# A change to a kernel

A Trainium2 kernel in Tile for eight cores. Each change is traced through the code before it is run; then its result is given, and at the end why.

## The inputs

From the reference program:

~~~python
D_MODEL = 1024
BATCH = 1
SEQ = 512
DEPTH = 2
MIX_WIDTH = D_MODEL
DIFF_HEADS = 4
DIFF_D = D_MODEL // 16
DIFF_DV = 2 * DIFF_D
GLA_HEADS = 4
GLA_DV = D_MODEL // 8
GLA_DK = GLA_DV // 2
GLA_GATE_RANK = 16
GLA_GATE_NORMALIZER = 16.0
GLA_CHUNK = 64
PEER_HEADS = 8
PEER_N_KEYS = 128
PEER_N_EXPERTS = PEER_N_KEYS * PEER_N_KEYS
PEER_D_KEY = 256
PEER_TOPK = 16
PEER_TOKEN_BLOCK = 128
ATTN_Q_BLOCK = 128
RMS_EPS = 1e-6
IN_SIZES = (
    DIFF_HEADS * 2 * DIFF_D,
    DIFF_HEADS * 2 * DIFF_D,
    DIFF_HEADS * DIFF_DV,
    GLA_HEADS * GLA_DK,
    GLA_HEADS * GLA_DK,
    GLA_HEADS * GLA_DV,
    GLA_HEADS * GLA_DV,
    GLA_GATE_RANK,
)
IN_COLS = sum(IN_SIZES)
kernel_name = "hymba_diffattn_gla_peer"
_drawn_inputs = setup_float32
def setup_float32(seed: int = 0) -> dict:
    key = jax.random.key(0)
    ks = jax.random.split(key, 20)
    def nrm(k, shape, scale):
        return jax.random.normal(k, shape, jnp.float32) * scale
    return {
        "x": nrm(ks[0], (BATCH, SEQ, D_MODEL), 1.0),
        "attn_norm_w": 1.0 + nrm(ks[1], (DEPTH, D_MODEL), 0.02),
        "w_in": nrm(ks[2], (DEPTH, D_MODEL, IN_COLS), D_MODEL ** -0.5),
        "diff_q_norm_w": 1.0 + nrm(ks[3], (DEPTH, DIFF_D), 0.02),
        "diff_k_norm_w": 1.0 + nrm(ks[4], (DEPTH, DIFF_D), 0.02),
        "lambda_q1": nrm(ks[5], (DEPTH, DIFF_D), 0.1),
        "lambda_k1": nrm(ks[6], (DEPTH, DIFF_D), 0.1),
        "lambda_q2": nrm(ks[7], (DEPTH, DIFF_D), 0.1),
        "lambda_k2": nrm(ks[8], (DEPTH, DIFF_D), 0.1),
        "diff_out_norm_w": 1.0 + nrm(ks[9], (DEPTH, DIFF_DV), 0.02),
        "gla_gate_w2": nrm(ks[10], (DEPTH, GLA_GATE_RANK, GLA_HEADS * GLA_DK), GLA_GATE_RANK ** -0.5),
        "gla_gate_b": nrm(ks[11], (DEPTH, GLA_HEADS * GLA_DK), 0.01),
        "gla_out_norm_w": 1.0 + nrm(ks[12], (DEPTH, GLA_DV), 0.02),
        "w_out": nrm(ks[13], (DEPTH, MIX_WIDTH, D_MODEL), MIX_WIDTH ** -0.5),
        "ffn_norm_w": 1.0 + nrm(ks[14], (DEPTH, D_MODEL), 0.02),
        "peer_w_q": nrm(ks[15], (DEPTH, D_MODEL, PEER_HEADS * PEER_D_KEY), D_MODEL ** -0.5),
        "peer_sub_keys": nrm(ks[16], (DEPTH, PEER_HEADS, 2, PEER_N_KEYS, PEER_D_KEY // 2),
                             (PEER_D_KEY // 2) ** -0.5),
        "peer_u": nrm(ks[17], (DEPTH, PEER_N_EXPERTS, D_MODEL), D_MODEL ** -0.5),
        "peer_v": nrm(ks[18], (DEPTH, PEER_N_EXPERTS, D_MODEL), PEER_HEADS ** -0.5),
    }
def setup_float32(seed=0):
    import zlib
    import numpy as np
    out = dict(_drawn_inputs(seed))
    spreads = {}
    factors = {'gla_gate_b': 4.12}
    for name, (base, spread) in spreads.items():
        noise = np.random.default_rng([zlib.crc32(name.encode()), seed]).standard_normal(out[name].shape)
        drawn = base * np.exp(spread * noise) if base else spread * noise
        out[name] = __import__('jax').numpy.asarray(drawn.astype(out[name].dtype))
    for name, factor in factors.items():
        out[name] = (out[name] * factor).astype(out[name].dtype)
    return out
def setup_inputs():
    return {k: jnp.asarray(v).astype(jnp.bfloat16) for k, v in setup_float32(0).items()}
~~~

## The kernel

This version passes the check below. Parts that the changes do not touch are left out, as marked.

~~~python
import math
import ml_dtypes
import numpy as np
import concourse.bass as bass
from concourse import mybir
F32 = mybir.dt.float32
BF = mybir.dt.bfloat16
HF = mybir.dt.float16
I32 = mybir.dt.int32
ALU = mybir.AluOpType
AF = mybir.ActivationFunctionType
AX = mybir.AxisListType
GROUPS = [list(range(8))]
EPS = 1e-6
NEG = -30000.0
AXES = ("core_a", "core_b", "hbm")
def input_shard_spec():
    return {
        "x": (None, AXES, None),
        "peer_u": (None, AXES, None),
        "peer_v": (None, AXES, None),
    }
class Region:
    def __init__(self, pool, base, size):
        self.pool, self.base, self.size, self.cur = pool, base, size, 0
    def t(self, shape, dtype, name):
        n = int(np.prod(shape[1:])) * mybir.dt.size(dtype)
        n = (n + 31) // 32 * 32
        off = self.cur
        self.cur += n
        assert self.cur <= self.size, (name, self.cur, self.size)
        return self.pool.tile(list(shape), dtype, name=name, tag=name, offset=self.base + off)
    def reset(self):
        self.cur = 0
# ... lines 35 to 37 left out
    same = (p[:, None] // 64) == (f[None, :] // 64)
# ... lines 39 to 59 left out
def kernel(tc, ins, outs):
# ... lines 61 to 63 left out
    V, S, P, T = nc.vector, nc.scalar, nc.gpsimd, nc.tensor
    with tc.sbuf_pool(name="sb", bufs=1) as sb, tc.psum_pool(name="ps", bufs=1) as pp:
        W0, X0, U0, V0, ST0, SK0, H0, M0 = 0, 49408, 98560, 131328, 164096, 172288, 176384, 184576
        misc = Region(sb, M0, 212800 - M0)
        vreg = Region(sb, V0, 32768)
        wreg = Region(sb, W0, 49408)
        cnt = [0]
        def bank(name, dt=F32, n=512):
            cnt[0] += 1
            return pp.tile([128, n], dt, name=f"{name}_{cnt[0]}", tag="b", bufs=6)
        def trbank():
            cnt[0] += 1
            return pp.tile([128, 1024], BF, name=f"tr_{cnt[0]}", tag="tr", bufs=2)
        cf = misc.t([128, 392], F32, "cf")
        cb = misc.t([128, 448], HF, "cb")
        idb = misc.t([128, 128], BF, "idb")
# ... lines 80 to 84 left out
        ident, dbase, iota, glam = cb[:, 0:128], cb[:, 128:192], cb[:, 192:320], cb[:, 320:448]
# ... lines 86 to 88 left out
        xT = misc.t([128, 8, 64], F32, "xT")
        hT = misc.t([128, 8, 64], HF, "hT")
        vecT = misc.t([128, 40], F32, "vecT")
# ... lines 92 to 100 left out
        kdblk = misc.t([128, 2, 128], HF, "kdblk")
        pb = misc.t([128, 2, 8, 64], HF, "pb")
        xw = misc.t([128, 8, 64], F32, "xw")
        sq = misc.t([128, 512], BF, "sq")
        rstd = misc.t([128, 64], F32, "rstd")
        xb = misc.t([128, 4, 128], BF, "xb")
        nwt = misc.t([128, 2, 64], F32, "nwt")
        nw2 = misc.t([128, 2, 16], F32, "nw2")
        blk1 = misc.t([128, 128], BF, "blk1")
        V.memset(blk1[:], 0.0)
        for h in range(2):
            V.memset(blk1[h * 64 : h * 64 + 64, h * 64 : h * 64 + 64], 1.0)
        RB, RC, RS = -3.3344031459193815, 4.997372951929578, 7.0914054661253605
        def rsqrt(y, x, scale, tmp):
            n = y.shape[-1]
            a, t = tmp[:, 0, 0:n], tmp[:, 1, 0:n]
            V.tensor_scalar(a, x, scale * RS, EPS * RS, ALU.mult, ALU.add)
            V.tensor_scalar(y.bitcast(I32), a.bitcast(I32), -0.5, 1597463007.0, ALU.mult, ALU.add)
            V.tensor_tensor(t, y, y, ALU.mult)
# ... lines 120 to 123 left out
        SYNC = mybir.DependencyInfo(mybir.DependencyClass.Sync, mybir.DependencyReason.DATA)
        NOSYNC = mybir.DependencyInfo(mybir.DependencyClass.NoSync, mybir.DependencyReason.DATA)
        def load(out, in_, after=None, lim=1300000):
# ... lines 127 to 129 left out
            for j, m in reversed(queue):
                left -= m
                if left < 0:
                    tc.add_manual_dep(i.ins, j.ins.name, SYNC, reason="bounded loads")
                    break
            if after is not None:
                tc.add_manual_dep(i.ins, after.ins.name, SYNC, reason="load after")
            queue.append((i, n))
        def follow(i, j):
            tc.add_manual_dep(i.ins, j.ins.name, NOSYNC, reason="order")
# ... lines 140 to 161 left out
        v_t = [None, None]
        skT = [None, None]
        uT = [None, None]
        def load_w_in(l, after=None, cut=8):
            w = sb.tile([128, 8, 1536], BF, name=f"w_a{l}", tag=f"w_a{l}", offset=W0)
            w2 = sb.tile([128, 8, 1536], BF, name=f"w_b{l}", tag=f"w_b{l}", offset=W0 + 24576)
# ... lines 168 to 172 left out
        def load_w_b(l, ks, after):
            for k in ks:
                load(w_in[l][1][:, k, :], ins["w_in"][l, k * 128 : (k + 1) * 128, 1536:3072], after)
        def load_w_o(l, ks=range(0, 8, 2), after=None):
            if w_o[l] is None:
                w_o[l] = sb.tile([128, 8, 1024], BF, name=f"w_o{l}", tag=f"w_o{l}", offset=X0 + 32768)
            w = w_o[l]
            for k in ks:
                load(w[:, k : k + 2, :], ins["w_out"][l, k * 128 : (k + 2) * 128, :].rearrange("(a p) c -> p a c", p=128), after)
        def load_w_q(l, after=None):
            w = sb.tile([128, 8, 2048], BF, name=f"w_q{l}", tag=f"w_q{l}", offset=X0)
            w_q[l] = w
            for k in range(8):
                load(w[:, k, :], ins["peer_w_q"][l, k * 128 : (k + 1) * 128, :], after, 2600000)
        def load_v(l, after=None):
            w = sb.tile([128, 16, 1024], BF, name=f"v{l}", tag=f"v{l}", offset=V0)
            v_t[l] = w
            for k in range(0, 16, 2):
                load(w[:, k : k + 2, :], ins["peer_v"][l, k * 128 : (k + 2) * 128, :].rearrange("(a p) c -> p a c", p=128), after)
        sks = [None, None]
        us = [None, None]
        def load_sk(l, after=None):
            sks[l] = []
            for half in range(2):
                st = sb.tile([128, 8, 128], BF, name=f"skn{l}{half}", tag=f"skn{l}{half}", offset=ST0 + half * 2048)
                load(st[:], ins["peer_sub_keys"][l, half * 4 : half * 4 + 4].rearrange("h c k d -> k (h c) d"), after)
                sks[l].append(st)
        def tr_sk(l, after):
            t = sb.tile([128, 16, 128], BF, name=f"skT{l}", tag=f"skT{l}", offset=SK0)
            skT[l] = t
            for half in range(2):
                ps = trbank()
                for i in range(8):
                    follow(T.transpose(ps[:, i * 128 : (i + 1) * 128], sks[l][half][:, i, :], idb[:]), after)
                S.copy(t[:, half * 8 : half * 8 + 8, :].rearrange("p a b -> p (a b)"), ps[:])
        def load_u(l, after=None):
            us[l] = [sb.tile([128, 1024], BF, name=f"un{l}{b}", tag=f"un{l}{b}", offset=U0 + b * 2048) for b in range(16)]
            for b in range(16):
                load(us[l][b][:], ins["peer_u"][l, b * 128 : (b + 1) * 128, :], after, 2600000 if l == 0 and b < 2 else 1300000)
        def tr_u(l, bs, after, wide=False, dve=True):
            for b in bs:
                ps = pp.tile([128, 1024], BF, name=f"trw{l}_{b}", tag="b", bufs=6) if wide else trbank()
                for i in range(8):
                    j = T.transpose(ps[:, i * 128 : (i + 1) * 128], us[l][b][:, i * 128 : (i + 1) * 128], idb[:])
                    if after is not None:
                        follow(j, after)
                anchors["tr"] = j
                dst, src = us[l][b][:], ps[:]
                if b % 2 == 0 and dve is not False:
                    j = V.tensor_copy(dst, src)
                    if dve is not True:
                        follow(j, dve)
                else:
                    S.copy(dst, src)
# ... lines 227 to 247 left out
        def small_sums(after):
            for h in range(2):
                follow(V.tensor_copy(pf2[:, h * 8 : h * 8 + 8], pf[:]), after)
            follow(V.tensor_tensor(lamp[:, 0], lamv[:, 0], lamv[:, 1], ALU.mult), after)
            follow(V.tensor_tensor(lamp[:, 1], lamv[:, 2], lamv[:, 3], ALU.mult), after)
            V.tensor_reduce(lams[:], lamp[:].rearrange("p a l d -> p (a l) d"), AX.X, ALU.add)
            for l in range(2):
                follow(V.tensor_scalar(wbc[:, l, :], wbc[:, l, :], 1.0 - lam_init(l), None, ALU.mult), after)
                follow(V.tensor_scalar(wbc[:, 2 + l, :], wbc[:, 2 + l, :], 0.5, None, ALU.mult), after)
        def lambdas(after):
            follow(S.activation(lame[:], lams[:], AF.Exp), after)
            for l in range(2):
                V.tensor_tensor(lams[:, l : l + 1], lame[:, l : l + 1], lame[:, 2 + l : 3 + l], ALU.subtract)
                V.tensor_scalar(lams[:, l : l + 1], lams[:, l : l + 1], lam_init(l), None, ALU.add)
                V.scalar_tensor_tensor(coef[:, l : l + 1], lams[:, l : l + 1], cf[:, 259:260], cf[:, 258:259], ALU.mult, ALU.add)
        ps = bank("vec")
        T.matmul(ps[:, 0:40], rows[:, :], idb[0:40, 0:40], start=True, stop=True)
        V.tensor_copy(vecT[:], ps[:, 0:40])
        V.scalar_tensor_tensor(qkw[:], vecT[:, 32:34], 0.125, vecT[:, 34:36], ALU.mult, ALU.mult)
        ps = trbank()
        for k in range(8):
            T.transpose(ps[:, k * 64 : (k + 1) * 64], xn[:, k * 128 : (k + 1) * 128], idb[0:64, 0:64])
        V.tensor_copy(xT[:].rearrange("p a b -> p (a b)"), ps[:, 0:512])
        def lam_init(l):
            return 0.8 - 0.6 * math.exp(-0.3 * l)
        anchors = {}
        def norm_piece(wcol, q, ps):
            xs = xT[:, q * 2 : q * 2 + 2, :]
            V.tensor_tensor(xw[:, q * 2 : q * 2 + 2, :], xs, vecT[:, wcol + q * 2 : wcol + q * 2 + 2].unsqueeze(2).broadcast_to([128, 2, 64]), ALU.mult)
            anchors["sq"] = S.activation(sq[:, q * 128 : q * 128 + 128], xs.rearrange("p a b -> p (a b)"), AF.Square)
            for k in range(2 * q, 2 * q + 2):
                anchors["nrm"] = T.matmul(ps[:, 0:64], ones, sq[:, k * 64 : (k + 1) * 64], start=(k == 0), stop=(k == 7))
        def warm(n, after):
            cnt[0] += 1
            t = pp.tile([128, 512], F32, name=f"warm_{cnt[0]}", tag="tr", bufs=2)
            for _ in range(n):
                follow(T.matmul(t[:, 0:128], ident, ident, start=True, stop=True), after)
        def norm_end(ps):
            rsqrt(rstd[:], ps[:, 0:64], 1.0 / 1024, nwt)
            for q in range(2):
                anchors["hT"] = V.tensor_tensor(hT[:, q * 4 : q * 4 + 4, :], xw[:, q * 4 : q * 4 + 4, :], rstd[:].unsqueeze(1).broadcast_to([128, 4, 64]), ALU.mult)
        def norm(wcol):
            V.tensor_tensor(xw[:], xT[:], vecT[:, wcol : wcol + 8].unsqueeze(2).broadcast_to([128, 8, 64]), ALU.mult)
            anchors["sq"] = S.activation(sq[:], xT[:].rearrange("p a b -> p (a b)"), AF.Square)
            ps = bank("nrm")
            for k in range(8):
                T.matmul(ps[:, 0:64], ones, sq[:, k * 64 : (k + 1) * 64], start=(k == 0), stop=(k == 7))
            norm_end(ps)
        def attention(l, after_tp, after_pay, fill):
            vreg.reset()
            L = f"_{l}"
            w, w2 = w_in[l]
            kT = vreg.t([128, 8, 256], HF, "kT" + L)
            vU = vreg.t([128, 8, 258], F32, "vU" + L)
            vUh = vU[:].bitcast(HF)
            payk = vreg.t([128, 256], HF, "payk" + L)
            payv = vreg.t([128, 258], F32, "payv" + L)
            payh = payv[:].bitcast(HF)
            sqb = vreg.t([128, 512], BF, "sqb" + L)
            nk = vreg.t([128, 3, 256], F32, "nk" + L)
            vg = vreg.t([128, 2, 128], HF, "vg" + L)
            gE = vreg.t([128, 384], F32, "gE" + L)
            gt = vreg.t([128, 128], F32, "gt" + L)
            kiT = vreg.t([128, 128], F32, "kiT" + L)
            sg = nk[:, 0:2, :]
            gs = vreg.t([128, 256], F32, "gs" + L)
            pr = [vreg.t([128, 512], HF, f"pr{i}" + L) for i in range(4)]
            dd = [vreg.t([128, 64], HF, f"dd{i}" + L) for i in range(4)]
            mix = vreg.t([128, 4, 128], HF, "mix" + L)
            mixT = vreg.t([128, 4, 128], HF, "mixT" + L)
# ... lines 318 to 321 left out
            qs = sb.tile([128, 8, 2, 64], HF, name="qs" + L, tag="qs" + L, offset=W0)
# ... lines 323 to 325 left out
            def pe(i):
                if order[0] is not None:
                    follow(i, order[0])
                order[0] = i
# ... lines 330 to 333 left out
            lr, bT = (pp.tile([128, 512], F32, name=n + L, tag="tr", bufs=2) for n in ("lr", "bT"))
            def mm_kq(a, ks):
                for k in ks:
                    for i in range(4):
                        c = (512, 0)[a] + ((i % 2) * 2 + i // 2) * 128
                        pe(T.matmul(kq[a][:, i * 64 : i * 64 + 64], w[:, k, c : c + 128], hT[:, k, :], start=(k == 0 and i == 0), stop=(k == 7 and i == 3)))
            def mm_v(ks):
                for k in ks:
                    for h in range(2):
                        pe(T.matmul(bV[hs[h], 0:256], hT[:, k, :], w[:, k, 1024 + h * 256 : 1280 + h * 256], start=(k == 0), stop=(k == 7)))
            def mm_lr(ks):
                for k in ks:
                    pe(T.matmul(lr[0:16, 0:64], wlr[:, l, k, :], hT[:, k, :], start=(k == 0), stop=(k == 7)))
            def mm_g(ks):
                for k in ks:
                    for h in range(2):
                        pe(T.matmul(bG[hs[h], 0:128], hT[:, k, :], w2[:, k, 256 + h * 128 : 384 + h * 128], start=(k == 0), stop=False))
                    for h in range(2):
                        pe(T.matmul(bG[hs[h], 128:384], hT[:, k, :], w2[:, k, 512 + h * 256 : 768 + h * 256], start=False, stop=(k == 7)))
            def mm_t(ks):
                for k in ks:
                    for n, c in ((0, 0), (1, 256)):
                        for h in range(2):
                            pe(T.matmul(bT[:, n * 128 + h * 64 : n * 128 + h * 64 + 64], w2[:, k, c + h * 128 : c + h * 128 + 128], hT[:, k, :],
                                        start=(k == 0 and n == 0 and h == 0), stop=(k == 7 and n == 1 and h == 1)))
            i_q = [None]
            def norm_kq(a):
                c_ = slice(a * 256, a * 256 + 256)
                S.activation(sqb[:, c_], kq[a][:, 0:256], AF.Square)
                pe(T.matmul(ss[a][:, 0:256], blk1[:], sqb[:, c_], start=True, stop=True))
                rsqrt(nk[:, 2, :], ss[a][:, 0:256], 1.0 / 64, nk)
                if a == 0:
                    i_pk = V.tensor_tensor(payk[:], kq[a][:, 0:256], nk[:, 2, :], ALU.mult)
                    if fill is not None:
                        fill(i_pk)
                else:
                    for m in range(2):
                        s_ = hs[m]
                        i_q[0] = V.scalar_tensor_tensor(qblk[s_, :, m * 64 : m * 64 + 64], kq[a][s_, 0:256].rearrange("p (g t) -> p g t", g=4), qkw[s_, l : l + 1],
                                               nk[s_, 2, :].rearrange("p (g t) -> p g t", g=4), ALU.mult, ALU.mult)
            def gates():
                S.copy(lrT[0:16, :], lr[0:16, 0:64])
                gg = bank("gg")
                for h in range(2):
                    pe(T.matmul(gg[hs[h], 0:128], lrT[:, :], w2a[:, l, h * 128 : h * 128 + 128], start=True, stop=True))
                if l == 1:
                    follow(S.activation(st[:, 60:61], st[:, 61:62], AF.Softplus), anchors["sq"])
                i_sp = S.activation(gt[:], gg[:, 0:128], AF.Softplus, scale=-1.0)
                S.activation(st[:, 62:63], gt[:, 0:1], AF.Exp, scale=-1.0)
                return gg, i_sp
            def sums(gg):
                pe(T.matmul(gg[:, 256:384], cf[:, 128:256], gt[:], start=True, stop=True))
                pe(T.matmul(gg[:, 384:386], gt[:], cf[:, 256:258], start=True, stop=True))
                pe(T.matmul(gg[:, 128:256], gt[:], cf[:, 0:128], start=True, stop=True))
            def payload(gg):
                S.activation(gE[:, 0:128], gg[:, 256:384], AF.Exp)
                V.tensor_copy(vg[:].rearrange("p a b -> p (a b)"), bG[:, 128:384])
                for h in range(2):
                    V.tensor_tensor(kdblk[hs[h], h, :], bG[hs[h], 0:128], gE[hs[h], 0:128], ALU.mult)
                V.tensor_copy(payv[:, 256:258], gg[:, 384:386])
                ub = bank("ub")
                for h in range(2):
                    for p in range(2):
                        T.matmul(ub[hs[p], h * 128 : h * 128 + 128], kdblk[:, h, p * 64 : p * 64 + 64], vg[:, p, :], start=True, stop=True)
                return V.tensor_copy(payh[:, 256:512], ub[:, 0:256])
            sc = []
            def scores():
                for i in range(4):
                    s_ = bank("sc")
                    pe(T.matmul(s_[:], ident, maskadd[:], start=True, stop=False))
                    sc.append(s_)
                for i in range(4):
                    pe(T.matmul(sc[i][:].rearrange("p (r t) -> p r t", r=8), qblk[:, i, :], kT[:, :, i * 64 : i * 64 + 64], start=False, stop=True))
                i_sc = order[0]
                if l == 0:
                    lambdas(i_sp)
                for i in range(4):
                    V.tensor_reduce(st[:, 16 + i : 17 + i], sc[i][:], AX.X, ALU.max, negate=True)
                    S.activation(pr[i][:], sc[i][:], AF.Exp, bias=st[:, 16 + i : 17 + i], accum_out=st[:, 20 + i : 21 + i])
                    V.reciprocal(st[:, 24 + i : 25 + i], st[:, 20 + i : 21 + i])
                    V.tensor_scalar(dd[i][:], dbase, st[:, 24 + i : 25 + i], coef[:, l : l + 1], ALU.mult, ALU.mult)
                return i_sc
            if l == 0:
                for k in range(8):
# ... lines 418 to 421 left out
                mm_lr(range(8))
                norm_kq(1)
                gg, i_sp = gates()
                S.copy(payh[:, 0:256], bV[:, 0:256])
                small_sums(i_q[0])
                mm_g(range(3))
                mm_t(range(3))
                sums(gg)
            else:
                mm_kq(0, range(8))
# ... lines 432 to 435 left out
                mm_v(range(8))
                norm_kq(1)
                gg, i_sp = gates()
                S.copy(payh[:, 0:256], bV[:, 0:256])
                mm_g(range(8))
                sums(gg)
                i_pay = payload(gg)
                mm_t(range(8))
            with tc.collective(replica_groups=GROUPS, shared_outs=[kT[:], vU[:]], sems=2) as cc:
                inc1 = cc.remote_dma_broadcast_einops(kT[:], payk[:], remote_sem=cc.sems[0], repeat="R p f -> S p R f")
                cc.wait_inc(cc.sems[0], inc1, acquire=[kT[:]])
                if l == 0:
                    for k in range(3, 6):
                        mm_g([k])
                        mm_t([k])
                    i_sc = scores()
                    for k in range(6, 8):
                        mm_g([k])
                    i_pay = payload(gg)
                    for k in range(6, 8):
                        mm_t([k])
                inc2 = cc.remote_dma_broadcast_einops(vU[:], payv[:], remote_sem=cc.sems[1], repeat="R p f -> S p R f")
                cc.wait_inc(cc.sems[1], inc2, acquire=[vU[:]])
            if l == 1:
                i_sc = scores()
            after_pay(i_pay)
            bO = pp.tile([128, 512], F32, name="bO" + L, tag="tr", bufs=2)
            S.activation(gE[:, 128:256], gg[:, 128:256], AF.Exp)
            S.activation(gE[:, 256:384], gg[:, 128:256], AF.Exp, scale=-1.0)
            V.scalar_tensor_tensor(qd32[:], bT[:, 0:128], 0.125, gE[:, 128:256], ALU.mult, ALU.mult)
            V.tensor_tensor(kiT[:], bT[:, 128:256], gE[:, 256:384], ALU.mult)
            S.copy(qd16[:], qd32[:])
            at = [bank("at") for _ in range(2)]
            for h in range(2):
                for p in range(2):
                    follow(T.matmul(at[p][hs[h], 0:64], kiT[hs[p], hs[h]], qd32[hs[p], hs[h]], start=True, stop=True), i_sc)
            for h in range(2):
                for p in range(2):
# ... lines 474 to 477 left out
            for k in range(8):
                for h in range(2):
                    i_go = T.matmul(bO[hs[h], 0:256], hT[:, k, :], w2[:, k, 1024 + h * 256 : 1280 + h * 256], start=(k == 0), stop=(k == 7))
                    follow(i_go, i_sc)
            anchors["post"] = i_go
            go = bO[:, 0:256]
            S.activation(sg[:, 0, :], go, AF.Tanh, scale=0.5)
            V.scalar_tensor_tensor(sg[:, 1, :], sg[:, 0, :], 1.0, go, ALU.add, ALU.mult)
            V.tensor_tensor(gs[:].rearrange("p (a e) -> p a e", a=2), sg[:, 1, :].rearrange("p (a e) -> p a e", a=2),
                            wbc[:, 2 + l, :].unsqueeze(1).broadcast_to([128, 2, 128]), ALU.mult)
            bl = vU[:, :, 256:258].rearrange("p r h -> p h r")
            bm, cs, c2, c3 = (cm[:, n, :].rearrange("p (h r) -> p h r", h=2) for n in range(4))
            V.tensor_tensor(bm, bl, pf[:].unsqueeze(1).broadcast_to([128, 2, 8]), ALU.mult)
            V.tensor_tensor_scan(cm[:, 1, :], rst[:], cm[:, 0, :], 0.0, ALU.mult, ALU.add)
            V.tensor_tensor(c2, cs, cs[:, :, 7:8].broadcast_to([128, 2, 8]), ALU.subtract)
            S.activation(c3, c2, AF.Exp, scale=-1.0)
            V.tensor_tensor(cd[:].rearrange("p h r c -> p (h r) c"), cm[:, 3, :].unsqueeze(2).broadcast_to([128, 16, 2]), pf2[:].unsqueeze(2).broadcast_to([128, 16, 2]), ALU.mult)
            def gla_inter():
                for h in range(2):
                    V.tensor_tensor(qs[:, :, h, :].rearrange("p m (a c) -> p m a c", c=2), qd16[:, hs[h]].rearrange("p (a c) -> p a c", c=2).unsqueeze(1).broadcast_to([128, 8, 32, 2]),
                                    cd[:, h, :, :].unsqueeze(2).broadcast_to([128, 8, 32, 2]), ALU.mult)
                for m in range(8):
                    for p in range(2):
                        for h in range(2):
                            T.matmul(og[p][hs[h], 0:128], qs[hs[p], m, h, :],
                                     vUh[hs[p], m, 256 + h * 128 : 384 + h * 128], start=False, stop=(m == 7))
            od = bank("od")
            for p in range(2):
                ap = bank("aT")
                apv = ap[:].rearrange("p (r q) -> p r q", r=8)
                for r in range(8):
                    for h in range(2):
                        i = p * 2 + h
                        T.matmul(apv[hs[h], r, :], pr[i][:, r * 64 : r * 64 + 64], dd[i][:], start=True, stop=True)
                if p == 0:
                    V.tensor_copy(pb[:, p], apv)
                else:
                    S.copy(pb[:, p], apv)
                if p == 0:
                    gla_inter()
            for p in range(2):
                for r in range(8):
                    for h in range(2):
                        i_od = T.matmul(od[hs[h], p * 128 : (p + 1) * 128], pb[hs[h], p, r, :], vUh[hs[h], r, p * 128 : 128 + p * 128], start=(r == 0), stop=(r == 7))
            xf = xT[:].rearrange("p a b -> p (a b)")
            warm(16, i_od)
            os = [t[:, 0:128] for t in og] + [od[:, p * 128 : p * 128 + 128] for p in range(2)]
            for i in range(4):
                S.activation(sqs[:], os[i], AF.Square, accum_out=st[:, 32 + i : 33 + i])
            rsqrt(st[:, 36:40], st[:, 32:36], 1.0 / 128, nw2)
            tm = [bank("tm", HF, 1024) for _ in range(2)]
            po = bank("po")
            for i in range(4):
                a, p = 1 - i // 2, i % 2
                gate = gs[:, p * 128 : (p + 1) * 128] if a else wbc[:, l, :]
                V.scalar_tensor_tensor(mix[:, a * 2 + p, :], os[i], st[:, 36 + i : 37 + i], gate, ALU.mult, ALU.mult)
                T.transpose(tm[a][:, p * 128 : (p + 1) * 128], mix[:, a * 2 + p, :], ident)
# ... lines 535 to 540 left out
            for a in (1, 0):
                for d in range(8):
                    for p in range(2):
                        for h in range(2):
                            i_po = T.matmul(po[:, d * 64 : (d + 1) * 64], w_o[l][:, a * 4 + h * 2 + p, d * 128 : (d + 1) * 128], mixT[:, a * 2 + p, h * 64 : h * 64 + 64],
                                            start=(a == 1 and d == 0 and p == 0 and h == 0), stop=(a == 0 and d == 7 and p == 1 and h == 1))
            warm(8, i_po)
            ps = bank("nrm")
            for q in range(4):
                xs = xf[:, q * 128 : q * 128 + 128]
                V.tensor_tensor(xs, xs, po[:, q * 128 : q * 128 + 128], ALU.add)
            for q in range(4):
                norm_piece(16 + l * 8, q, ps)
            norm_end(ps)
            if after_tp is not None:
                after_tp(anchors["post"])
            return i_po
        def peer(l, after_se, after_g, pre_u, last):
            L = f"_{l}"
            wreg.reset()
            oh = [[wreg.t([128, 16, 128], HF, f"oh{j}{i}" + L) for i in range(3)] for j in range(2)]
            wreg.cur = 32768
            hall = sb.tile([128, 8, 8, 64], HF, name="hall" + L, tag="hall" + L, offset=H0)
            act = sb.tile([128, 16, 512], HF, name="act" + L, tag="act" + L, offset=X0)
            grecv = sb.tile([128, 4, 8, 256], HF, name="gr" + L, tag="gr" + L, offset=X0 + 16384)
            gsend = sb.tile([128, 4, 8, 256], HF, name="gsd" + L, tag="gsd" + L, offset=X0 + 32768)
            ysend = sb.tile([128, 4, 8, 128], HF, name="ysd" + L, tag="ysd" + L, offset=X0 + 16384)
            yrecv = sb.tile([128, 4, 8, 128], HF, name="yr" + L, tag="yr" + L, offset=X0 + 24576)
            qT = wreg.t([128, 16, 64], HF, "qT" + L)
            se = wreg.t([128, 8, 128], F32, "se" + L)
            s2 = wreg.t([128, 2, 128], F32, "s2" + L)
            mm = wreg.t([128, 8, 16], F32, "mm" + L)
            ic = wreg.t([128, 8, 16], I32, "ic" + L)
            cand = wreg.t([128, 4, 50], F32, "cand" + L)
            code = wreg.t([128, 4, 50], I32, "code" + L)
            cd2 = wreg.t([128, 2, 50], F32, "cd2" + L)
            bst = wreg.t([128, 4, 16], F32, "bst" + L)
            pst = wreg.t([128, 4, 16], F32, "pst" + L)
            pk = wreg.t([128, 4, 50], F32, "pk" + L)
            ex = wreg.t([128, 4, 50], F32, "ex" + L)
# ... lines 581 to 584 left out
            with tc.collective(replica_groups=GROUPS, shared_outs=[hall[:]], sems=1) as cc:
                inc = cc.remote_dma_broadcast_einops(hall[:].rearrange("p r k t -> p r (k t)"), hT[:].rearrange("p k t -> p (k t)"),
                                                     remote_sem=cc.sems[0], repeat="R p f -> S p R f")
                cc.wait_inc(cc.sems[0], inc, acquire=[hall[:]])
            EARLY = 6
            def dense(es):
# ... lines 591 to 634 left out
            for a0, na, nb in ((0, 1, 16), (1, 1, 8), (2, 1, 5), (3, 1, 4), (4, 1, 3), (5, 3, 2), (8, 8, 1)):
                n = na * nb
                for dst, src, op in ((cand, mv, ALU.add), (code, iv, ALU.bitwise_or)):
                    d = dst[:, :, off : off + n]
                    A_, B_ = src[:, :, 0, a0 : a0 + na], src[:, :, 1, 0:nb]
# ... lines 640 to 681 left out
            with tc.collective(replica_groups=GROUPS, shared_outs=[grecv[:]], sems=4) as cc:
                for q in range(4):
# ... lines 684 to 695 left out
                    inc = cc.remote_dma_broadcast_einops(grecv[:, q], gsend[:, q], remote_sem=cc.sems[q], rearrange="R p S f -> S p R f")
                    cc.wait_inc(cc.sems[q], inc, acquire=[grecv[:, q]])
                    dense([9 + q])
            dense(range(13, 16))
            for e in range(16):
                av = act[:, e, :].rearrange("p (r q t) -> p r q t", r=8, q=4)
                i_w = V.tensor_tensor(av, av, grecv[:, :, :, e * 16 : e * 16 + 16].rearrange("p q r t -> p r q t"), ALU.mult)
                if e == 0:
                    i_w0 = i_w
            after_g(i_w0)
            nps = pp.tile([128, 512], F32, name=f"nps{l}", tag="tr", bufs=2) if not last else None
            def finish(q, after):
                pz = bank("pz")
                for r in range(8):
                    i = T.matmul(pz[:, 0:128], ident, yrecv[:, q, r, :], start=(r == 0), stop=(r == 7))
                    if after is not None:
                        follow(i, after)
                anchors[l] = i
                xs = xT[:, q * 2 : q * 2 + 2, :].rearrange("p a b -> p (a b)")
                if not last:
                    V.tensor_tensor(xs, xs, pz[:, 0:128], ALU.add)
                    return
                V.tensor_tensor(xb[:, q, :], xs, pz[:, 0:128], ALU.add)
                po = bank("pout")
                for b in range(2):
                    T.matmul(po[b * 64 : b * 64 + 64, 0:128], xb[:, q, b * 64 : b * 64 + 64], idb[:], start=True, stop=True)
                V.tensor_copy(yo[:, q, :], po[:, 0:128])
            if last:
                yo = sb.tile([128, 4, 128], BF, name="yo", tag="yo", offset=H0)
                yall = sb.tile([128, 4, 8, 128], BF, name="yall", tag="yall", offset=W0)
            with tc.collective(replica_groups=GROUPS, shared_outs=[yrecv[:]] + ([yall[:]] if last else []), sems=8 if last else 4) as cc:
                def out_piece(q, after):
                    finish(q, after)
                    if last:
                        cc.remote_dma_broadcast_einops(yall[:, q], yo[:, q, :], remote_sem=cc.sems[4 + q], repeat="R p f -> S p R f")
                    else:
                        norm_piece((l + 1) * 8, q, nps)
                for q in range(4):
                    for d in range(2):
                        py = bank("py")
                        db = q * 2 + d
                        for e in range(16):
                            i_v = anchors["py"] = T.matmul(py[:], v_t[l][:, e, db * 128 : (db + 1) * 128], act[:, e, :], start=(e == 0), stop=(e == 15))
                        dst = ysend[:, q, :, d * 64 : d * 64 + 64]
                        src = py[:].rearrange("p (r t) -> p r t", r=8)
                        S.copy(dst, src)
                        if d == 0:
                            i_d0 = i_v
                    inc = cc.remote_dma_broadcast_einops(yrecv[:, q], ysend[:, q], remote_sem=cc.sems[q], rearrange="R p S f -> S p R f")
                    if q > 0:
                        cc.wait_inc(cc.sems[q - 1], inc, acquire=[yrecv[:, q - 1]])
                        out_piece(q - 1, i_d0)
                if not last:
                    tr_u(1, range(6), i_v, wide=True)
                cc.wait_inc(cc.sems[3], inc, acquire=[yrecv[:, 3]])
                out_piece(3, None)
                if last:
                    for q in range(4):
                        cc.wait_inc(cc.sems[4 + q], 16, acquire=[yall[:, q]])
            if last:
                for q in range(4):
                    for b in range(2):
                        c = q * 256 + b * 128
                        eng = nc.sync if b == 0 else nc.scalar
                        eng.dma_start(out=out[0, :, c : c + 128].rearrange("(r t) c -> t r c", r=8), in_=yall[b * 64 : b * 64 + 64, q])
            else:
                norm_end(nps)
            return i_v
        def after_key0(i):
            load_w_b(0, range(5, 8), i)
            load_w_o(0)
        def after_pay0(i):
            load_sk(0)
            load_w_q(0)
            load_u(0)
# ... lines 771 to 774 left out
        def after_g0(i):
            load_w_in(1, i)
            load_u(1)
        peer(0, lambda i: load_v(0, i), after_g0, lambda e, i: tr_u(0, [e + 2] if e < 14 else [], i, dve=False), False)
        load_sk(1, anchors["hT"])
        load_w_o(1, after=anchors["hT"])
        tr_u(1, range(6, 8), anchors["nrm"], dve=False)
        warm(8, anchors["tr"])
        attention(1, None, lambda i: load_w_q(1, i), None)
        tr_sk(1, anchors["nrm"])
        tr_u(1, [8], anchors["nrm"], dve=False)
        peer(1, lambda i: load_v(1, i), lambda i: None, lambda e, i: tr_u(1, [e + 9] if e < 7 else [], i, dve=False), True)
~~~

## The check

Each version is built for the chip and then run in the instruction-level simulator with its race detector on. The run must end, and the outputs must be finite and agree with the reference within bounds. A version can fail by a data race, a semaphore race, a deadlock, NaN or inf, wrong values, a read of memory that it has not written, or a refusal by the build. The simulator fills memory that was never written with NaN and refuses most reads of bytes that still belong to an earlier tile. Tile gives a tile its slot at its first write; tiles of one tag take their slots in the order in which the code first writes them, while other ready work may be reordered; a deadlock over slots is found when the kernel is built.

## Change 1, to the kernel above

~~~diff
--- before.py
+++ after.py
@@ -103,7 +103,8 @@
         xw = misc.t([128, 8, 64], F32, "xw")
         sq = misc.t([128, 512], BF, "sq")
         rstd = misc.t([128, 64], F32, "rstd")
-        xb = misc.t([128, 4, 128], BF, "xb")
+        xb = misc.t([128, 512], BF, "xb")
+        ysum = misc.t([128, 128], F32, "ysum")
         nwt = misc.t([128, 2, 64], F32, "nwt")
         nw2 = misc.t([128, 2, 16], F32, "nw2")
         blk1 = misc.t([128, 128], BF, "blk1")
@@ -271,11 +272,11 @@
         def lam_init(l):
             return 0.8 - 0.6 * math.exp(-0.3 * l)
         anchors = {}
-        def norm_piece(wcol, q, ps):
-            xs = xT[:, q * 2 : q * 2 + 2, :]
-            V.tensor_tensor(xw[:, q * 2 : q * 2 + 2, :], xs, vecT[:, wcol + q * 2 : wcol + q * 2 + 2].unsqueeze(2).broadcast_to([128, 2, 64]), ALU.mult)
-            anchors["sq"] = S.activation(sq[:, q * 128 : q * 128 + 128], xs.rearrange("p a b -> p (a b)"), AF.Square)
-            for k in range(2 * q, 2 * q + 2):
+        def norm_piece(wcol, k0, n, ps):
+            xs = xT[:, k0 : k0 + n, :]
+            V.tensor_tensor(xw[:, k0 : k0 + n, :], xs, vecT[:, wcol + k0 : wcol + k0 + n].unsqueeze(2).broadcast_to([128, n, 64]), ALU.mult)
+            anchors["sq"] = S.activation(sq[:, k0 * 64 : (k0 + n) * 64], xs.rearrange("p a b -> p (a b)"), AF.Square)
+            for k in range(k0, k0 + n):
                 anchors["nrm"] = T.matmul(ps[:, 0:64], ones, sq[:, k * 64 : (k + 1) * 64], start=(k == 0), stop=(k == 7))
         def warm(n, after):
             cnt[0] += 1
@@ -298,11 +299,13 @@
             L = f"_{l}"
             w, w2 = w_in[l]
             kT = vreg.t([128, 8, 256], HF, "kT" + L)
-            vU = vreg.t([128, 8, 258], F32, "vU" + L)
-            vUh = vU[:].bitcast(HF)
+            vA = vreg.t([128, 8, 256], HF, "vA" + L)
+            Uf = vreg.t([128, 8, 130], F32, "Uf" + L)
+            U = Uf[:].bitcast(HF)
             payk = vreg.t([128, 256], HF, "payk" + L)
-            payv = vreg.t([128, 258], F32, "payv" + L)
-            payh = payv[:].bitcast(HF)
+            payv = vreg.t([128, 256], HF, "payv" + L)
+            payu = vreg.t([128, 130], F32, "payu" + L)
+            payh = payu[:].bitcast(HF)
             sqb = vreg.t([128, 512], BF, "sqb" + L)
             nk = vreg.t([128, 3, 256], F32, "nk" + L)
             vg = vreg.t([128, 2, 128], HF, "vg" + L)
@@ -390,12 +393,12 @@
                 V.tensor_copy(vg[:].rearrange("p a b -> p (a b)"), bG[:, 128:384])
                 for h in range(2):
                     V.tensor_tensor(kdblk[hs[h], h, :], bG[hs[h], 0:128], gE[hs[h], 0:128], ALU.mult)
-                V.tensor_copy(payv[:, 256:258], gg[:, 384:386])
+                V.tensor_copy(payu[:, 128:130], gg[:, 384:386])
                 ub = bank("ub")
                 for h in range(2):
                     for p in range(2):
                         T.matmul(ub[hs[p], h * 128 : h * 128 + 128], kdblk[:, h, p * 64 : p * 64 + 64], vg[:, p, :], start=True, stop=True)
-                return V.tensor_copy(payh[:, 256:512], ub[:, 0:256])
+                return V.tensor_copy(payh[:, 0:256], ub[:, 0:256])
             sc = []
             def scores():
                 for i in range(4):
@@ -422,7 +425,7 @@
                 mm_lr(range(8))
                 norm_kq(1)
                 gg, i_sp = gates()
-                S.copy(payh[:, 0:256], bV[:, 0:256])
+                S.copy(payv[:], bV[:, 0:256])
                 small_sums(i_q[0])
                 mm_g(range(3))
                 mm_t(range(3))
@@ -436,28 +439,31 @@
                 mm_v(range(8))
                 norm_kq(1)
                 gg, i_sp = gates()
-                S.copy(payh[:, 0:256], bV[:, 0:256])
+                S.copy(payv[:], bV[:, 0:256])
                 mm_g(range(8))
                 sums(gg)
                 i_pay = payload(gg)
                 mm_t(range(8))
-            with tc.collective(replica_groups=GROUPS, shared_outs=[kT[:], vU[:]], sems=2) as cc:
+            with tc.collective(replica_groups=GROUPS, shared_outs=[kT[:], vA[:], Uf[:]], sems=3) as cc:
                 inc1 = cc.remote_dma_broadcast_einops(kT[:], payk[:], remote_sem=cc.sems[0], repeat="R p f -> S p R f")
+                inc2 = cc.remote_dma_broadcast_einops(vA[:], payv[:], remote_sem=cc.sems[1], repeat="R p f -> S p R f")
                 cc.wait_inc(cc.sems[0], inc1, acquire=[kT[:]])
                 if l == 0:
-                    for k in range(3, 6):
+                    for k in range(3, 5):
                         mm_g([k])
                         mm_t([k])
                     i_sc = scores()
-                    for k in range(6, 8):
+                    for k in range(5, 8):
                         mm_g([k])
                     i_pay = payload(gg)
-                    for k in range(6, 8):
+                    for k in range(5, 8):
                         mm_t([k])
-                inc2 = cc.remote_dma_broadcast_einops(vU[:], payv[:], remote_sem=cc.sems[1], repeat="R p f -> S p R f")
-                cc.wait_inc(cc.sems[1], inc2, acquire=[vU[:]])
+                inc3 = cc.remote_dma_broadcast_einops(Uf[:], payu[:], remote_sem=cc.sems[2], repeat="R p f -> S p R f")
+                cc.wait_inc(cc.sems[1], inc2, acquire=[vA[:]])
+                cc.wait_inc(cc.sems[2], inc3, acquire=[Uf[:]])
             if l == 1:
                 i_sc = scores()
+                tr_u(1, [8], i_sc, dve=False)
             after_pay(i_pay)
             bO = pp.tile([128, 512], F32, name="bO" + L, tag="tr", bufs=2)
             S.activation(gE[:, 128:256], gg[:, 128:256], AF.Exp)
@@ -485,7 +491,7 @@
             V.scalar_tensor_tensor(sg[:, 1, :], sg[:, 0, :], 1.0, go, ALU.add, ALU.mult)
             V.tensor_tensor(gs[:].rearrange("p (a e) -> p a e", a=2), sg[:, 1, :].rearrange("p (a e) -> p a e", a=2),
                             wbc[:, 2 + l, :].unsqueeze(1).broadcast_to([128, 2, 128]), ALU.mult)
-            bl = vU[:, :, 256:258].rearrange("p r h -> p h r")
+            bl = Uf[:, :, 128:130].rearrange("p r h -> p h r")
             bm, cs, c2, c3 = (cm[:, n, :].rearrange("p (h r) -> p h r", h=2) for n in range(4))
             V.tensor_tensor(bm, bl, pf[:].unsqueeze(1).broadcast_to([128, 2, 8]), ALU.mult)
             V.tensor_tensor_scan(cm[:, 1, :], rst[:], cm[:, 0, :], 0.0, ALU.mult, ALU.add)
@@ -500,7 +506,7 @@
                     for p in range(2):
                         for h in range(2):
                             T.matmul(og[p][hs[h], 0:128], qs[hs[p], m, h, :],
-                                     vUh[hs[p], m, 256 + h * 128 : 384 + h * 128], start=False, stop=(m == 7))
+                                     U[hs[p], m, h * 128 : 128 + h * 128], start=False, stop=(m == 7))
             od = bank("od")
             for p in range(2):
                 ap = bank("aT")
@@ -508,7 +514,7 @@
                 for r in range(8):
                     for h in range(2):
                         i = p * 2 + h
-                        T.matmul(apv[hs[h], r, :], pr[i][:, r * 64 : r * 64 + 64], dd[i][:], start=True, stop=True)
+                        i_at = T.matmul(apv[hs[h], r, :], pr[i][:, r * 64 : r * 64 + 64], dd[i][:], start=True, stop=True)
                 if p == 0:
                     V.tensor_copy(pb[:, p], apv)
                 else:
@@ -518,9 +524,13 @@
             for p in range(2):
                 for r in range(8):
                     for h in range(2):
-                        i_od = T.matmul(od[hs[h], p * 128 : (p + 1) * 128], pb[hs[h], p, r, :], vUh[hs[h], r, p * 128 : 128 + p * 128], start=(r == 0), stop=(r == 7))
+                        i_od = T.matmul(od[hs[h], p * 128 : (p + 1) * 128], pb[hs[h], p, r, :], vA[hs[h], r, p * 128 : 128 + p * 128], start=(r == 0), stop=(r == 7))
             xf = xT[:].rearrange("p a b -> p (a b)")
-            warm(16, i_od)
+            if l == 0:
+                warm(20, i_od)
+            else:
+                tr_u(1, range(9, 11), i_od, dve=False)
+                warm(3, anchors["tr"])
             os = [t[:, 0:128] for t in og] + [od[:, p * 128 : p * 128 + 128] for p in range(2)]
             for i in range(4):
                 S.activation(sqs[:], os[i], AF.Square, accum_out=st[:, 32 + i : 33 + i])
@@ -550,7 +560,7 @@
                 xs = xf[:, q * 128 : q * 128 + 128]
                 V.tensor_tensor(xs, xs, po[:, q * 128 : q * 128 + 128], ALU.add)
             for q in range(4):
-                norm_piece(16 + l * 8, q, ps)
+                norm_piece(16 + l * 8, 2 * q, 2, ps)
             norm_end(ps)
             if after_tp is not None:
                 after_tp(anchors["post"])
@@ -564,8 +574,8 @@
             act = sb.tile([128, 16, 512], HF, name="act" + L, tag="act" + L, offset=X0)
             grecv = sb.tile([128, 4, 8, 256], HF, name="gr" + L, tag="gr" + L, offset=X0 + 16384)
             gsend = sb.tile([128, 4, 8, 256], HF, name="gsd" + L, tag="gsd" + L, offset=X0 + 32768)
-            ysend = sb.tile([128, 4, 8, 128], HF, name="ysd" + L, tag="ysd" + L, offset=X0 + 16384)
-            yrecv = sb.tile([128, 4, 8, 128], HF, name="yr" + L, tag="yr" + L, offset=X0 + 24576)
+            ysend = sb.tile([128, 4096], HF, name="ysd" + L, tag="ysd" + L, offset=X0 + 16384)
+            yrecv = sb.tile([128, 4096], HF, name="yr" + L, tag="yr" + L, offset=X0 + 24576)
             qT = wreg.t([128, 16, 64], HF, "qT" + L)
             se = wreg.t([128, 8, 128], F32, "se" + L)
             s2 = wreg.t([128, 2, 128], F32, "s2" + L)
@@ -704,60 +714,73 @@
                     i_w0 = i_w
             after_g(i_w0)
             nps = pp.tile([128, 512], F32, name=f"nps{l}", tag="tr", bufs=2) if not last else None
-            def finish(q, after):
-                pz = bank("pz")
-                for r in range(8):
-                    i = T.matmul(pz[:, 0:128], ident, yrecv[:, q, r, :], start=(r == 0), stop=(r == 7))
+            pieces = [(0, 2), (2, 2), (4, 2), (6, 1), (7, 1)]
+            NP = len(pieces)
+            def part(t, i, m):
+                k0, n = pieces[i]
+                return t[:, k0 * m : (k0 + n) * m]
+            def ex(t, i):
+                return part(t, i, 512).rearrange("p (s f) -> p s f", s=8)
+            def finish(i, after):
+                k0, n = pieces[i]
+                xs = xT[:, k0 : k0 + n, :].rearrange("p a b -> p (a b)")
+                y = ex(yrecv, i)
+                if i < NP - 1:
+                    V.tensor_reduce(ysum[:, 0 : n * 64], y.rearrange("p s f -> p f s"), AX.X, ALU.add)
+                    pz = ysum
+                else:
+                    pz = bank("pz")
+                    for r in range(8):
+                        j = T.matmul(pz[:, 0 : n * 64], ident, y[:, r, :], start=(r == 0), stop=(r == 7))
+                    anchors[l] = j
+                if not last:
+                    V.tensor_tensor(xs, xs, pz[:, 0 : n * 64], ALU.add)
+                    return
+                xbs = part(xb, i, 64)
+                V.tensor_tensor(xbs, xs, pz[:, 0 : n * 64], ALU.add)
+                po = bank("pout")
+                for b in range(n):
+                    j = T.matmul(po[b * 64 : b * 64 + 64, 0:128], xbs[:, b * 64 : b * 64 + 64], idb[:], start=True, stop=True)
                     if after is not None:
-                        follow(i, after)
-                anchors[l] = i
-                xs = xT[:, q * 2 : q * 2 + 2, :].rearrange("p a b -> p (a b)")
-                if not last:
-                    V.tensor_tensor(xs, xs, pz[:, 0:128], ALU.add)
-                    return
-                V.tensor_tensor(xb[:, q, :], xs, pz[:, 0:128], ALU.add)
-                po = bank("pout")
-                for b in range(2):
-                    T.matmul(po[b * 64 : b * 64 + 64, 0:128], xb[:, q, b * 64 : b * 64 + 64], idb[:], start=True, stop=True)
-                V.tensor_copy(yo[:, q, :], po[:, 0:128])
+                        follow(j, after)
+                V.tensor_copy(yo[0 : n * 64, i, :], po[0 : n * 64, 0:128])
             if last:
-                yo = sb.tile([128, 4, 128], BF, name="yo", tag="yo", offset=H0)
-                yall = sb.tile([128, 4, 8, 128], BF, name="yall", tag="yall", offset=W0)
-            with tc.collective(replica_groups=GROUPS, shared_outs=[yrecv[:]] + ([yall[:]] if last else []), sems=8 if last else 4) as cc:
-                def out_piece(q, after):
-                    finish(q, after)
+                yo = sb.tile([128, NP, 128], BF, name="yo", tag="yo", offset=H0)
+                yall = sb.tile([128, NP, 8, 128], BF, name="yall", tag="yall", offset=W0)
+            with tc.collective(replica_groups=GROUPS, shared_outs=[yrecv[:]] + ([yall[:]] if last else []), sems=2 * NP if last else NP) as cc:
+                def out_piece(i, after):
+                    k0, n = pieces[i]
+                    finish(i, after)
                     if last:
-                        cc.remote_dma_broadcast_einops(yall[:, q], yo[:, q, :], remote_sem=cc.sems[4 + q], repeat="R p f -> S p R f")
+                        cc.remote_dma_broadcast_einops(yall[0 : n * 64, i], yo[0 : n * 64, i, :], remote_sem=cc.sems[NP + i], repeat="R p f -> S p R f")
                     else:
-                        norm_piece((l + 1) * 8, q, nps)
-                for q in range(4):
-                    for d in range(2):
+                        norm_piece((l + 1) * 8, k0, n, nps)
+                for i, (k0, n) in enumerate(pieces):
+                    for d in range(n):
                         py = bank("py")
-                        db = q * 2 + d
+                        db = k0 + d
                         for e in range(16):
-                            i_v = anchors["py"] = T.matmul(py[:], v_t[l][:, e, db * 128 : (db + 1) * 128], act[:, e, :], start=(e == 0), stop=(e == 15))
-                        dst = ysend[:, q, :, d * 64 : d * 64 + 64]
-                        src = py[:].rearrange("p (r t) -> p r t", r=8)
-                        S.copy(dst, src)
+                            i_v = T.matmul(py[:], v_t[l][:, e, db * 128 : (db + 1) * 128], act[:, e, :], start=(e == 0), stop=(e == 15))
+                        S.copy(ex(ysend, i)[:, :, d * 64 : d * 64 + 64], py[:].rearrange("p (r t) -> p r t", r=8))
                         if d == 0:
                             i_d0 = i_v
-                    inc = cc.remote_dma_broadcast_einops(yrecv[:, q], ysend[:, q], remote_sem=cc.sems[q], rearrange="R p S f -> S p R f")
-                    if q > 0:
-                        cc.wait_inc(cc.sems[q - 1], inc, acquire=[yrecv[:, q - 1]])
-                        out_piece(q - 1, i_d0)
+                    inc = cc.remote_dma_broadcast_einops(ex(yrecv, i), ex(ysend, i), remote_sem=cc.sems[i], rearrange="R p S f -> S p R f")
+                    if i > 0:
+                        cc.wait_inc(cc.sems[i - 1], inc, acquire=[ex(yrecv, i - 1)])
+                        out_piece(i - 1, i_d0)
                 if not last:
                     tr_u(1, range(6), i_v, wide=True)
-                cc.wait_inc(cc.sems[3], inc, acquire=[yrecv[:, 3]])
-                out_piece(3, None)
+                cc.wait_inc(cc.sems[NP - 1], inc, acquire=[ex(yrecv, NP - 1)])
+                out_piece(NP - 1, None)
                 if last:
-                    for q in range(4):
-                        cc.wait_inc(cc.sems[4 + q], 16, acquire=[yall[:, q]])
+                    for i, (k0, n) in enumerate(pieces):
+                        cc.wait_inc(cc.sems[NP + i], 16, acquire=[yall[0 : n * 64, i]])
             if last:
-                for q in range(4):
-                    for b in range(2):
-                        c = q * 256 + b * 128
-                        eng = nc.sync if b == 0 else nc.scalar
-                        eng.dma_start(out=out[0, :, c : c + 128].rearrange("(r t) c -> t r c", r=8), in_=yall[b * 64 : b * 64 + 64, q])
+                for i, (k0, n) in enumerate(pieces):
+                    for b in range(n):
+                        c = (k0 + b) * 128
+                        eng = nc.sync if (i + b) % 2 == 0 else nc.scalar
+                        eng.dma_start(out=out[0, :, c : c + 128].rearrange("(r t) c -> t r c", r=8), in_=yall[b * 64 : b * 64 + 64, i])
             else:
                 norm_end(nps)
             return i_v
@@ -782,5 +805,5 @@
         warm(8, anchors["tr"])
         attention(1, None, lambda i: load_w_q(1, i), None)
         tr_sk(1, anchors["nrm"])
-        tr_u(1, [8], anchors["nrm"], dve=False)
-        peer(1, lambda i: load_v(1, i), lambda i: None, lambda e, i: tr_u(1, [e + 9] if e < 7 else [], i, dve=False), True)
+        tr_u(1, [11], anchors["nrm"], dve=False)
+        peer(1, lambda i: load_v(1, i), lambda i: None, lambda e, i: tr_u(1, [e + 12] if e < 4 else [], i, dve=False), True)
~~~

### Trace

1. The hunks, in order.
- misc: `xb` becomes [128, 512] BF (same 1024 B); `ysum` [128, 128] F32 is new (512 B).
- `norm_piece` takes `k0, n` in place of `q`.
- `vU`/`payv` are split into `vA`, `Uf`, `payv`, `payu` in vreg.
- `payload` writes `payu`; the `bV` copies write `payv`.
- The attention collective has 3 semaphores and 3 sends; the k split is 3-4 and 5-7.
- `tr_u(1, [8])` moves to after `scores` of layer 1; blocks 9-10 replace its warm matmuls (tag "tr").
- Reads go through `Uf`, `U` and `vA`.
- `ysend`/`yrecv` are flat [128, 4096]; the tail has five pieces, with 5 or 10 semaphores, `yo`/`yall` widened to NP, and new `finish`, `out_piece` and output DMAs.
- The last calls move the `tr_u` indices to 11 and 12-15.

2. Space. vreg had `vU` 8·258·4 = 8256 and `payv` 1032 rounded to 1056. Now `vA` is 4096 and `Uf` 8·130·4 = 4160, together 8256; `payv` is 512 and `payu` 520 rounded to 544, together 1056. The vreg total is unchanged. In misc the growth is 512 B in a region of 28224 B; several of its tiles are in omitted lines, so the total cannot be formed. `yall` takes 5·8·128·2 = 10240 B from W0, inside the 24576 B of the `oh` tiles. `yo` takes 1280 B at H0, inside the 8192 B of `hall`.

3. Are all bytes of the payloads written before they are sent? `S.copy(payv[:], bV[:, 0:256])` fills all 256 columns, before the collective in both layers. `payh` is `payu` as 260 halves: `payh[:, 0:256]` comes from `ub` and `payu[:, 128:130]`, halves 256-259, from `gg[:, 384:386]`. In layer 0 `payload(gg)` stands before the `inc3` send; in layer 1 it precedes the collective. Every sent byte has a writer.

4. Do the receivers read the same layout? `U[hs[p], m, h*128 : 128+h*128]` covers halves 0-255 of each 260-half row, the old 256-511. `bl = Uf[:, :, 128:130]` takes the two floats after them. `vA[hs[h], r, p*128 : 128+p*128]` matches the old first 256 halves. The waits are `cc.sems[1], inc2` for `vA` and `cc.sems[2], inc3` for `Uf`, each with its own acquire, one send per semaphore. Both stand before `gla_inter` and the `od` matmuls.

5. Contraction coverage in layer 0: `mm_g` runs 0-2, then 3-4, then 5-7; `mm_t` runs 0-2, 3-4, 5-7. Each k is met once, with the start at k = 0 and the stop at k = 7. `payload` follows the last `mm_g`, so `bG` is complete. `scores` in between uses its own `sc` banks.

6. Could the new transposes deadlock on tag "tr", which has two slots? In layer 1 `lr` and `bT` hold them. `lr` ends at `S.copy(lrT...)` in `gates`, so block 8 takes that slot and leaves it at its own `S.copy` (dve=False). `bO` comes next and can use that slot; it needs nothing from `bT`'s readers. After `i_od`, blocks 9 and 10 and then the warm tile come one after another. `bO` ends at the `sg` operations, which need only `bO`, and `bT` ends at `qd32` and `kiT`. No holder depends on a later tile of the tag. The definition of `og` is left out; two `og` tiles holding both slots of "tr" to the end would already have starved `bO` there, since the `mix` operations that read `og` need `gs`, which comes from `bO`, so they are elsewhere.

7. Is each block of `us[1]` transposed exactly once? `range(6)` in peer 0, 6-7 after it, 8 after `scores`, 9-10 after `i_od`, 11 before peer 1, and `e + 12` for e < 4 gives 12-15. That is 16 blocks, each in place, and each no later than before relative to `dense`. The order edges point to earlier TensorE instructions (`i_sc`, `i_od`), so no cycle arises.

8. Piece indexing. `part(t, i, 512)` gives columns 0:1024, 1024:2048, 2048:3072, 3072:3584, 3584:4096: disjoint and complete. `ex` splits each into 8 rows of n·64. For i = 0 the copies fill f = 0:64 and 64:128; for i = 3 and 4 only d = 0, filling f = 0:64. Each send therefore reads written bytes, and the receive side has the same shape.

9. Does `def ex(t, i)` break the earlier tile `ex`? Both are locals of `peer`. The function is bound after `dense(range(13, 16))` and `after_g`; earlier code has already run with the tile. The printed code after it uses only the function. `anchors["py"]` loses its writer, and no printed line reads it.

10. Semaphores of the tail. Sends use sems 0-4, `yall` sends NP+0 to NP+4, and `sems=2 * NP` is 10. At i the wait is on `cc.sems[i - 1]` with the `inc` of send i; at i = 3 piece 2 has f = 128 while send 3 has f = 64. Does `inc` depend on the row length? The Trainium skill states that engine count follows the slowest dimension, which is 128 partitions in both, so printed facts give no difference. The `yall` wait of 16 with 64 partitions: 64 is divisible by 16, so that rule too gives the full count. How the collective builder derives its increment is not printed.

11. `finish` for i < 4: `tensor_reduce` on VectorE sums s for [128, n·64, 8] into F32 `ysum`, in SBUF, along the free axis, which is legal. The add reads `ysum[:, 0:n*64]`, written just before; the next reduce overwrites it only after a wait that Tile places. In i = 4 `pz` is a bank with 8 accumulating matmuls on [128, 64].

12. Last layer: `xbs` is `xb[:, k0*64:(k0+n)*64]`, so every matmul operand is written. For n = 1 only `po[0:64]` is written, and the copy reads `po[0:64]` into `yo[0:64, i]`; the send, the wait and the output DMA all take 0:64. The upper halves of `yall` for pieces 3 and 4 are never read. The outputs use c = (k0+b)·128, giving 0, 128, ..., 896 once each.

13. `norm_piece` with (6,1) and (7,1): `vecT` columns wcol+6 and wcol+7, `sq` 384:448 and 448:512, start at k = 0 and stop at k = 7, so `nps` is complete before `norm_end`. The attention calls with (2q, 2) give the old columns.

14. Bank order in the tail: up to eight `py` banks are freed by ScalarE copies that wait on no receive except through earlier `Square` activations. Those need the receive of piece i-1, already sent before. All cores run the same order, so no cycle of sends and waits forms.

15. No fault follows from the printed lines. The riskiest new access is the half-partition `yall[0:64, i]` exchange; it is closed by `acquire=[yall[0 : n * 64, i]]` and by output DMAs limited to b < n. What remains open is the misc total, the builder's handling of ten semaphores, and the increments for unequal pieces. The forecast is a pass.

Verdict before the run: it passes the check (chance of passing: 82 in 100).

### Result

The version passed the check.

## Why change 1 passed

A near version deadlocked:

~~~text
concourse.bass_interp.DeadlockException: Deadlock detected!
Tile ysum_0_1660 (needed by I-1738, InstTensorReduce from kernel.py::729) is waiting for a slot of tag 'ysum_0' (without tag= or offset=, a tile's tag is its name) of pool 'sb' (bufs=1); live tiles on the bytes of that tag's free slots: w_b1_1610.
If tiles on the same bytes must be live at the same time, give one of them other bytes, for example with offset= or a larger ring window.
Core 0, ins I-1739, InstTensorTensor from kernel.py::737 deadlocked waiting for instruction I-1738, InstTensorReduce from kernel.py::729 to complete in instruction I-1739
[cut]
~~~

From that version to this one:

~~~diff
--- before.py
+++ after.py
@@ -105,4 +105,5 @@
         rstd = misc.t([128, 64], F32, "rstd")
         xb = misc.t([128, 512], BF, "xb")
+        ysum = misc.t([128, 128], F32, "ysum")
         nwt = misc.t([128, 2, 64], F32, "nwt")
         nw2 = misc.t([128, 2, 16], F32, "nw2")
@@ -716,5 +717,4 @@
             pieces = [(0, 2), (2, 2), (4, 2), (6, 1), (7, 1)]
             NP = len(pieces)
-            ysum = wreg.t([128, 128], F32, "ysum" + L)
             def part(t, i, m):
                 k0, n = pieces[i]
~~~

The easiest place to break was the new scratch tile `ysum`, first written by `V.tensor_reduce(ysum[:, 0 : n * 64], ...)` in the tail of `peer`. Here it is `misc.t([128, 128], F32, "ysum")`. `misc` starts at M0 = 184576, exactly where `hall` ends (H0 176384 + 8192), so no printed weight or exchange tile shares its bytes.

The near version differs only in `ysum = wreg.t([128, 128], F32, "ysum" + L)`. The printed wreg tiles from 32768 on sum to 12320 B, so it lay at W0 + 45088 or later. `w_b1` covers W0 + 24576 to W0 + 49152. In layer 0, `after_g(i_w0)` runs `load_w_in(1, i)` before the tail, so `w_b1` is first written before `ysum_0` and takes the bytes. The message names this: `ysum_0` waits for a slot, the live tile there is `w_b1`.

`w_b1` is released only after attention of layer 1 has read it, for example in the `i_go` matmuls. Those need `hT`, hence `norm_end(nps)`, hence `xT` updated from `ysum`. That closes a cycle. The TensorTensor that waits on the reduce in the message is likely that `xT` add.

The rule comes from the message and the check's text: a tile gets its slot at first write, and waits while a live tile holds its bytes.

On a chip. No chip run of this version is shown, and a pass in the simulator leaves that open.

The trace in hindsight. No step decided the real risk. Step 2 counted `ysum` as 512 B of growth and step 11 checked its legality; neither asked which live tile shares its bytes. Step 10 rests on a wrong basis: "64 is divisible by 16, so that rule too gives the full count". The 16 of a push is 8 senders adding 2 each, whatever the partitions or row length. That settles the doubt about unequal pieces.

The pass settles the other doubts of step 15: the misc total fits and ten semaphores are accepted. Step 6 rested on the left-out `og` lines, step 7 on left-out `dense` lines for its remark about order. Step 1 is wrong about one hunk: in layer 1 the blocks 9 and 10 do not replace all the warm matmuls, since `warm(3, anchors["tr"])` stays, and layer 0 goes from 16 to 20. Step 14 names only the `Square` activations, which the tail of the last layer does not have; there the `pout` matmuls, which need the receive of piece i-1, may stand before later `py` matmuls in TensorE's queue. Its conclusion holds, because that piece was sent before.

To carry over. When a change adds a scratch tile at a fixed offset, list the tiles already live on those bytes at its first write, prefetched weights of the next layer included, and check whether their last reader depends on the scratch.
